# A change to a kernel

A Trainium2 kernel in raw Bass. Each change is traced through the code before it is run; then its result is given, and at the end why.

## The inputs

From the reference program:

~~~python
D_MODEL = 1024
BATCH = 1
SEQ = 512
DEPTH = 2
N_MEM = 256
EPS = 1e-6
POOL_WINDOWS = (2, 4, 8, 16)
POOL_MAX_W = max(POOL_WINDOWS)
POOL_GROUPS = len(POOL_WINDOWS)
POOL_WIDTH = D_MODEL // 2
POOL_GROUP_DIM = POOL_WIDTH // POOL_GROUPS
SGU_WIDTH = D_MODEL // 2
SGU_GROUPS = 4
SGU_GROUP_DIM = SGU_WIDTH // SGU_GROUPS
SGU_CHUNK = 128
EVEN_IN = POOL_WIDTH + 2 * SGU_WIDTH
DIL_HEADS = 8
DIL_HEAD_DIM = 64
DIL_WIDTH = DIL_HEADS * DIL_HEAD_DIM
DIL_PAIRS = ((128, 1), (512, 4), (2048, 16))
DIL_BLOCK = 128
ROPE_THETA = 500000.0
ROPE_DIM = DIL_HEAD_DIM // 4
RET_HEADS = 4
RET_HEAD_DIM = 128
RET_WIDTH = RET_HEADS * RET_HEAD_DIM
RET_CHUNK = 128
RET_THETA = 10000.0
ODD_SIZES = (DIL_WIDTH, DIL_WIDTH, DIL_WIDTH, RET_WIDTH, RET_WIDTH, RET_WIDTH, RET_WIDTH)
ODD_IN = sum(ODD_SIZES)
XATTN_HEADS = 4
XATTN_HEAD_DIM = D_MODEL // XATTN_HEADS
D_FF = -(-8 * D_MODEL // (3 * 256)) * 256
N_EVEN = (DEPTH + 1) // 2
N_ODD = DEPTH // 2
_drawn_inputs = setup_inputs
def setup_inputs(seed: int = 0) -> dict:
    key = jax.random.key(seed)
    ks = iter(jax.random.split(key, 32))
    f32 = jnp.float32
    def normal(shape, fan_in):
        return jax.random.normal(next(ks), shape, f32) * (fan_in ** -0.5)
    def gain(shape):
        return 1.0 + 0.02 * jax.random.normal(next(ks), shape, f32)
    return {
        "x": jax.random.normal(next(ks), (BATCH, SEQ, D_MODEL), f32),
        "mem": jax.random.normal(next(ks), (BATCH, N_MEM, D_MODEL), f32),
        "even_mix_norm": gain((N_EVEN, D_MODEL)),
        "even_w_in": normal((N_EVEN, D_MODEL, EVEN_IN), D_MODEL),
        "pool_w": normal((N_EVEN, POOL_GROUPS, POOL_GROUP_DIM, POOL_GROUP_DIM), POOL_GROUP_DIM),
        "pool_scale": gain((N_EVEN, POOL_WIDTH)),
        "sgu_norm": gain((N_EVEN, SGU_WIDTH)),
        "sgu_w": normal((N_EVEN, SGU_GROUPS, SGU_CHUNK, SGU_CHUNK), SGU_CHUNK),
        "sgu_b": gain((N_EVEN, SGU_GROUPS, SGU_CHUNK)),
        "even_w_out": normal((N_EVEN, POOL_WIDTH + SGU_WIDTH, D_MODEL), POOL_WIDTH + SGU_WIDTH),
        "odd_mix_norm": gain((N_ODD, D_MODEL)),
        "odd_w_in": normal((N_ODD, D_MODEL, ODD_IN), D_MODEL),
        "odd_w_out": normal((N_ODD, DIL_WIDTH + RET_WIDTH, D_MODEL), DIL_WIDTH + RET_WIDTH),
        "xattn_norm": gain((DEPTH, D_MODEL)),
        "mem_norm": gain((DEPTH, D_MODEL)),
        "xattn_wq": normal((DEPTH, D_MODEL, D_MODEL), D_MODEL),
        "xattn_wkv": normal((DEPTH, D_MODEL, 2 * D_MODEL), D_MODEL),
        "xattn_wo": normal((DEPTH, D_MODEL, D_MODEL), D_MODEL),
        "ffn_norm": gain((DEPTH, D_MODEL)),
        "ffn_w_gate_up": normal((DEPTH, D_MODEL, 2 * D_FF), D_MODEL),
        "ffn_w_down": normal((DEPTH, D_FF, D_MODEL), D_FF),
        "final_norm": gain((D_MODEL,)),
    }
def setup_inputs(seed=0):
    import zlib
    import numpy as np
    out = dict(_drawn_inputs(seed))
    spreads = {}
    factors = {'even_mix_norm': 3.057,
     'pool_scale': 4.463,
     'sgu_norm': 8.0,
     'sgu_b': 6.559,
     'odd_mix_norm': 4.555,
     'xattn_norm': 8.0,
     'mem_norm': 8.0,
     'ffn_norm': 3.24,
     'final_norm': 2.754}
    for name, (base, spread) in spreads.items():
        noise = np.random.default_rng([zlib.crc32(name.encode()), seed]).standard_normal(out[name].shape)
        drawn = base * np.exp(spread * noise) if base else spread * noise
        out[name] = __import__('jax').numpy.asarray(drawn.astype(out[name].dtype))
    for name, factor in factors.items():
        out[name] = (out[name] * factor).astype(out[name].dtype)
    return out
~~~

## The kernel

This version passes the check below. Parts that the changes do not touch are left out, as marked.

~~~python
from contextlib import ExitStack
import numpy as np
import concourse.bass as bass
from concourse import mybir
F32 = mybir.dt.float32
F32R = mybir.dt.float32r
ACT = mybir.ActivationFunctionType
ALU = mybir.AluOpType
AX = mybir.AxisListType
P = 128
D = 1024
S = 512
M = 256
KT = D // P
# ... lines 15 to 17 left out
FT = DFF // P
EPS = 1e-6
LAYERS = 2
RING = 4
LEAD = 3
UW = 1024
# ... lines 24 to 31 left out
PLAIN = 4
# ... lines 33 to 38 left out
FOLDS = KT // 2
# ... lines 40 to 42 left out
FOLD_UNIT = {1: 0, 7: 1, 2: 2, 4: 3}
FOLD_SUM = {6: 1, 5: 0, 3: 2}
PLAIN_K = 16
F_DN, F_FOLD, F_END = 2 * FT, 2 * FT + KT, 2 * FT + KT + 4 * FOLDS
KV_UNIT = (0, U_KV + U_MIX0 + U_X + F_END + U_MIX1)
# ... lines 48 to 50 left out
UNITS = F_UNIT[1] + F_END
# ... lines 52 to 54 left out
A_Q, A_XO, A_O, A_X = 0, 8, 16, 24
A_DN, A_F = 2 * PLAIN, 2 * PLAIN + KT
KV_ACC = (0, A_KV + A_MIX0 + A_X + A_F + B_MIX1)
MIX_ACC = (A_KV, KV_ACC[1] - B_MIX1)
X_ACC = (A_KV + A_MIX0, KV_ACC[1] + A_KV)
F_ACC = tuple(a + A_X for a in X_ACC)
# ... lines 61 to 83 left out
    for layer in range(LAYERS):
# ... lines 85 to 116 left out
def program(nc, d):
    who, aux_at = aux_plan()
    with ExitStack() as ctx:
        def sem(name):
            return ctx.enter_context(nc.semaphore(name))
# ... lines 122 to 134 left out
        t_last = at("t_last", 40, [P, UW])
# ... lines 136 to 193 left out
        raw = fixed("raw", [P, RING, UW])
        w_hi = fixed("w_hi", [P, RING, UW], F32R)
        w_lo = fixed("w_lo", [P, RING, UW], F32R)
# ... lines 197 to 200 left out
        t_mid = memT[:, 0:KT // 2, :].rearrange("p a b -> p (a b)")
        t_pre = memT[:, KT // 2:KT, :].rearrange("p a b -> p (a b)")
        fin_g = t_pre
# ... lines 204 to 233 left out
        raw_in = [sem(f"raw_in{i}") for i in range(RING)]
        hi_ready = sem("hi_ready")
        lo_ready = sem("lo_ready")
        unit_used = sem("unit_used")
        acc_done = sem("acc_done")
# ... lines 239 to 283 left out
        bhi_ready = sem("bhi_ready")
        blo_ready = sem("blo_ready")
        s3_ready = sem("s3_ready")
        s_ready = sem("s_ready")
        shi_ready = sem("shi_ready")
        slo_ready = sem("slo_ready")
        product_done = sem("product_done")
        copied = sem("copied")
        quarter_ready = sem("quarter_ready")
        gate_ready = sem("gate_ready")
        up_ready = sem("up_ready")
        ahi_ready = sem("ahi_ready")
        fb_ready = sem("fb_ready")
        fbhi_ready = sem("fbhi_ready")
        fblo_ready = sem("fblo_ready")
# ... lines 299 to 304 stand in the diff
        fcopied = sem("fcopied")
        fquarter_ready = sem("fquarter_ready")
        fold_added = sem("fold_added")
        act_ready = sem("act_ready")
        shifted = sem("shifted")
        rot_half = sem("rot_half")
        rot_ready = sem("rot_ready")
        dhi_ready = sem("dhi_ready")
        dlo_ready = sem("dlo_ready")
        dve_step = sem("dve_step")
        max_ready = sem("max_ready")
        exp_ready = sem("exp_ready")
        p_ready = sem("p_ready")
        rvar_ready = sem("rvar_ready")
        rrstd_ready = sem("rrstd_ready")
# ... lines 320 to 331 left out
        def slot_free(eng, n, i=None):
            ends, count = used[n]
            eng.wait_ge(fold_done if ends == "fold" else product_done if ends is None else acc_done if ends else unit_used,
                        lin(count, i, RING))
# ... lines 336 to 375 left out
        def pair_cols(ring, layer, q):
            n = pair_unit(layer, q) % RING
# ... lines 378 to 392 left out
        def order_of(layer, i):
            return LAST_ORDER if (layer, i) == (LAYERS - 1, FOLDS - 1) else FOLD_ORDER
        def fold_at(layer, i, m):
            return 7 * (FOLDS * layer + i) + order_of(layer, i).index(m) + 1
        def fold_copy_at(layer, i, m):
            return 3 * (FOLDS * layer + i) + {1: 1, 7: 2, 6: 3}[m]
        def fold_quarter_at(layer, i, c):
            order = (11, 21, 22) if (layer, i) == (LAYERS - 1, FOLDS - 1) else (11, 22, 21)
            return 3 * (FOLDS * layer + i) + order.index(c) + 1
        def folded(layer, i):
            return 3 * (FOLDS * layer + i + 1)
        short = {F_UNIT[layer] + F_DN + j for layer in range(LAYERS) for j in range(KT)}
        def unit_cols(n):
            return slice(0, DFF - 2 * UW if n in short else UW)
        def plain_unit(layer, j):
            return F_UNIT[layer] + F_DN + j
        def fold_unit(layer, i, m=1):
            return F_UNIT[layer] + F_FOLD + 4 * i + FOLD_UNIT[m]
        def fold_number(layer, i):
# ... lines 412 to 417 stand in the diff
                e = 3
            return auxs[e] if (i + layer) % 2 else accs[(F_ACC[layer] + A_DN + e) % 4]
        def fold_part(layer, i, m, e):
            return fold_bank(layer, i, m)[:, half(e)]
        def fold_moving(m, k):
            if m in (7, 5, 6):
                return fb_both[:, :, (7, 5, 6).index(m), k, :]
            return fold_both[:, :, k + (0 if m in (1, 4) else KT), half(1 if m in (3, 4) else 0)]
        def fold_tmp(layer, i, c):
            if (layer, i) == (LAYERS - 1, FOLDS - 1):
                return fold_sum_copy(c)
            return tmp[:, 0 if c in (11, 21) else 1, :]
        def fold_sum_copy(c):
            return {11: tmp[:, 2, :], 21: tmp[:, 3, :], 22: rstd_row[:, :]}[c]
        def fold_half(m):
# ... lines 433 to 468 left out
        for layer in range(LAYERS):
# ... lines 470 to 486 left out
            rows_used(F_ACC[layer], 2 * PLAIN)
# ... lines 488 to 490 left out
            rows_used(F_ACC[layer] + A_DN, KT)
            for i in range(FOLDS):
                for m in FOLD_UNIT:
                    used.append(("fold", fold_at(layer, i, m)))
# ... lines 495 to 498 left out
        def _(sp):
            def mem_part(q):
                sp.dma_start(memT[:, 2 * q:2 * q + 2, :], d["mem_t"][:, 2 * q:2 * q + 2, :]).then_inc(mem_in[q + 1], 16)
            def half_unit(j, e):
                c = slice(e * (UW // 2), (e + 1) * (UW // 2))
                sp.dma_start(raw[:, j, c], d["weights"][j, :, c]).then_inc(raw_in[j] if e else first_in[j], 16)
# ... lines 505 to 514 left out
            sp.dma_start(raw[:, 3, :], d["weights"][3]).then_inc(raw_in[3], 16)
            with sp.Fori(1, UNITS // RING) as i:
                for j in range(RING):
                    sp.wait_ge(lo_ready, i * RING + (j - RING + 1))
                    sp.dma_start(raw[:, j, :], d["weights"][bass.ds(i * RING + j, 1)].rearrange("a p n -> p (a n)"))\
                        .then_inc(raw_in[j], 16)
# ... lines 521 to 532 left out
        def _(act):
            def split(n, i=None):
                if n >= UNITS:
                    return
                s = n % RING
                act.wait_ge(raw_in[s], lin(16 * (n // RING + 1), i, 16))
                if n >= RING:
                    slot_free(act, n - RING, i)
                c = unit_cols(n)
                act.activation(w_hi[:, s, c], raw[:, s, c], ACT.Copy).then_inc(hi_ready, 1)
# ... lines 543 to 567 left out
            act.dma_start(raw[:, 0, 0:UW // 2], d["weights"][0, :, 0:UW // 2]).then_inc(first_in[0], 16)
            act.wait_ge(const_set, 4)
            act.activation(warm[:, :], mean_w[:, :], ACT.Copy)
            def half_split(j, e):
                c = slice(e * (UW // 2), (e + 1) * (UW // 2))
                act.wait_ge(raw_in[j] if e else first_in[j], 16)
                act.activation(w_hi[:, j, c], raw[:, j, c], ACT.Copy).then_inc(hi_ready if e else first_hi, 1)
# ... lines 575 to 643 left out
            for g in range(4):
                act.wait_ge(acc_done, a0 + A_POOL + g + 1)
# ... lines 646 to 656 left out
            def cross_attention(layer):
# ... lines 658 to 671 left out
                def parts(h):
                    for e in range(2):
                        t = a0 + A_XO + 2 * h + e
                        act.wait_ge(acc_done, t + 1)
# ... lines 676 to 679 left out
                for j in range(KT):
# ... lines 681 to 687 left out
                    elif j >= 3 and j % 2:
# ... lines 689 to 699 left out
            def ffn(layer):
                u0, a0 = F_UNIT[layer], F_ACC[layer]
                pr0 = layer * PLAIN
                def scaled_input():
                    act.wait_ge(acc_done, a0)
# ... lines 705 to 715 left out
                def pair_hi(q):
                    n = pair_unit(layer, q)
                    act.wait_ge(raw_in[n % RING], 16 * (n // RING + 1))
                    act.wait_ge(s3_ready, PAIRS * layer + q + 1)
                    slot_free(act, n - RING)
                    slot_free(act, n + 1 - RING)
                    act.activation(pair_cols(w_hi, layer, q), pair_cols(raw, layer, q), ACT.Copy).then_inc(hi_ready, 2)
# ... lines 723 to 748 left out
                        act.wait_ge(product_done, product_at(layer, PAIRS - 1, 3))
                        act.wait_ge(up_ready, third_at(layer, PAIRS - 1, 3))
                    else:
                        act.wait_ge(fb_ready, 4 * layer + {7: 1, 5: 2, 6: 3, 4: 4}[m])
                    act.activation(fold_high(m), fold_raw(m), ACT.Copy).then_inc(fbhi_ready, 1)
                def fold_hi_part(i, m):
                    n = fold_unit(layer, i, m)
                    act.wait_ge(raw_in[n % RING], 16 * (n // RING + 1))
                    if m == 7:
                        act.wait_ge(third_in, 16 * (fold_number(layer, i) + 1))
                    slot_free(act, n - RING)
                    act.activation(w_hi[:, n % RING, :], raw[:, n % RING, :], ACT.Copy).then_inc(hi_ready, 1)
                def fold_sum_hi(i, m):
                    if i:
# ... lines 763 to 772 stand in the diff
                    act.wait_ge(fold_done, fold_at(layer, i, m))
                    if i:
                        act.wait_ge(fquarter_ready, fold_quarter_at(layer, i - 1, {1: 11, 6: 21, 7: 22}[m]))
                    else:
                        act.wait_ge(quarter_ready, quarters_at(layer, PAIRS - 1))
                    dst = {1: tmp[:, 2, :], 6: tmp[:, 3, :], 7: rstd_row[:, :]}[m]
                    act.activation(dst, fold_bank(layer, i, m)[:, :], ACT.Copy).then_inc(fcopied, 1)
                def down_square(j):
                    norm = 3 * layer + 3
                    act.wait_ge(fold_added, folded(layer, j // 2))
                    if j >= 3:
                        act.wait_ge(sq_added, (KT - 1) * (norm - 1) + j - 2)
                    act.activation(sqsum[:, :] if j == 0 else tmp[:, j % 2, :], hT[:, j, :], ACT.Square).then_inc(sq_ready, 1)
                def next_hi(j):
                    if j == 0:
                        act.wait_ge(fold_done, fold_at(layer, FOLDS - 1, 5))
# ... lines 789 to 814 left out
                for q in range(PAIRS):
# ... lines 816 to 830 left out
                    elif not last:
# ... lines 832 to 856 left out
                for i in range(FOLDS):
                    last = i == FOLDS - 1
                    if last and layer == LAYERS - 1:
                        act.wait_ge(fslo_ready, fold_sums_at(layer, i, 5))
# ... lines 861 to 864 left out
                    elif layer == 0:
                        split(u0 + F_END)
# ... lines 867 to 875 left out
                    elif layer == 0:
                        split(u0 + F_END + 1)
# ... lines 878 to 882 left out
                    elif layer == 0:
                        split(u0 + F_END + 2)
# ... lines 885 to 895 left out
            def last_square(j, e, added):
                act.wait_ge(fold_added, folded(LAYERS - 1, FOLDS - 2) + added)
# ... lines 898 to 908 left out
            def odd_mixer():
                a0, u0 = MIX_ACC[1], MIX_UNIT[1]
                act.wait_ge(acc_done, a0)
# ... lines 912 to 974 left out
                for p in range(DIL_H // 2):
# ... lines 976 to 981 left out
                    act.wait_ge(acc_done, t + 1)
# ... lines 983 to 993 left out
                def head_scale(h):
                    t = a0 + B_R + h
                    act.wait_ge(acc_done, t + 1)
# ... lines 997 to 1020 left out
        def _(pool):
# ... lines 1022 to 1024 left out
            pool.memset(a_pad[:, :, 0:PAD], 0.0).then_inc(const_set, 1)
            pool.wait_ge(const_set, 4)
            def power(dst, src, n):
                pool.tensor_tensor(dst, src, mexp[:, 0:n], ALU.pow).then_inc(rstd_ready, 1)
            def norm_power(norm):
                pool.wait_ge(aux_free_v, freed_v(aux_at["mean", norm]))
                power(rstd_tok[:, :], var_e[:, :], TT)
            def add_squares(norm, tiles=KT, first=1):
                for j in range(first, tiles):
                    n = (KT - 1) * (norm - 1) + j
                    pool.wait_ge(sq_ready, 8 * (norm - 1) + j + 1)
                    if j > 1:
                        pool.wait_ge(sq_added, n - 1)
                    pool.tensor_tensor(sqsum[:, :], sqsum[:, :], tmp[:, j % 2, :], ALU.add).then_inc(sq_added, 1)
            def third_sum(layer, i):
# ... lines 1040 to 1062 stand in the diff
            pool.wait_ge(var_ready, 2)
            power(rstd_tok[:, :], var_e[:, :], TT)
            pool.wait_ge(c0_in, 16 * 5)
            pool.affine_select(out=ws_t[:, :, :], in_=ws_t[:, :, :], compare_op=ALU.is_ge, fill=0.0, base=0,
                               pattern=[[0, 4], [1, P]], channel_multiplier=-1).then_inc(ws_masked, 1)
            steps = 0
            for g, win in enumerate(WINDOWS):
                pool.wait_ge(acc_drained, MIX_ACC[0] + A_A + g + 1)
                if g == 0:
                    pool.wait_ge(var_ready, 3)
                    power(rstd_v[:, :], var_v[:, :], TT)
                if g:
                    pool.wait_ge(win_ready, g)
                src, width = a_pad[:, g, :], 1
                buf = 0
# ... lines 1078 to 1092 left out
            for layer in range(LAYERS):
# ... lines 1094 to 1103 left out
                for norm in (3 * layer + 1, 3 * layer + 2):
                    add_squares(norm)
# ... lines 1106 to 1111 left out
        def _(dve):
# ... lines 1113 to 1117 left out
            def split(n, i=None):
                if n >= UNITS:
                    return
                s = n % RING
                dve.wait_ge(hi_ready, lin(n + 1, i, RING))
                c = unit_cols(n)
                dve.tensor_tensor(w_lo[:, s, c], raw[:, s, c], w_hi[:, s, c].bitcast(F32), ALU.subtract)\
                    .then_inc(lo_ready, 1)
            def acc(t):
                return accs[t % 4]
            def u_lo_part(norm, j, gcol):
                hi, lo = (uf_hi, uf_lo) if norm in (2, 5) else (u_hi, u_lo)
                dve.wait_ge(uhi_ready, 8 * norm + j + 1)
                dve.scalar_tensor_tensor(out=lo[:, j, :], in0=hT[:, j, :], scalar=vecs[:, gcol + j:gcol + j + 1],
                                         in1=hi[:, j, :].bitcast(F32), op0=ALU.mult, op1=ALU.subtract)\
                    .then_inc(u_ready, 1)
            def y_lo_part(j, src, count, ready, scale=None):
                dve.wait_ge(part_hi, count)
                if scale is None:
                    ins = dve.tensor_tensor(y_lo[:, j, :], src, y_hi[:, j, :].bitcast(F32), ALU.subtract)
                else:
                    ins = dve.scalar_tensor_tensor(out=y_lo[:, j, :], in0=src, scalar=scale,
                                                   in1=y_hi[:, j, :].bitcast(F32), op0=ALU.mult, op1=ALU.subtract)
                ins.then_inc(ready, 1)
# ... lines 1142 to 1152 left out
            def scaled(t, dst, sems=None, f=None):
                dve.wait_ge(acc_done, t + 1)
# ... lines 1155 to 1160 left out
            def scaled_tok(t, dst, i):
                dve.wait_ge(acc_done, t + 1)
                dve.tensor_scalar(dst, acc(t)[:, :], rstd_tok[:, i:i + 1], None, ALU.mult).then_inc(acc_drained, 1)
            def mem_lo_part(layer, j):
                c = C_MN + 8 * layer + j
                dve.wait_ge(mhi_ready, 8 * layer + j + 1)
                dve.scalar_tensor_tensor(out=mem_lo[:, j, :], in0=memT[:, j, :], scalar=vecs[:, c:c + 1],
                                         in1=mem_hi[:, j, :].bitcast(F32), op0=ALU.mult, op1=ALU.subtract)\
                    .then_inc(mlo_ready, 1)
            def out_tile(j):
                k = aux_at["out"] + j
                if j == 0:
                    dve.wait_ge(fin_in, 16)
                    dve.wait_ge(fold_done, fold_at(1, FOLDS - 1, 7))
# ... lines 1175 to 1192 left out
            def residual_phase(layer, norm, a0, u0, per, gcol, with_mem=False):
                for j in range(KT):
                    for e in range(per):
                        split(u0 + per * j + e + LEAD)
                    dve.wait_ge(acc_done, a0 + j + 1)
# ... lines 1198 to 1205 left out
            def kv_drain(layer, o):
                t = KV_ACC[layer] + o
                j = kv_tile_of(layer, o)
                dve.wait_ge(acc_done, t + 1)
# ... lines 1210 to 1215 left out
            def kv_lo_parts(layer, n):
                for o in kv_split_due(layer, n):
                    j = kv_tile_of(layer, o)
                    dve.wait_ge(kvhi_ready, A_KV * layer + o + 1)
                    dve.tensor_tensor(kv_tile(j, xk_lo, xv_lo), kv_tile(j, xk, xv),
                                      kv_tile(j, xk_hi, xv_hi).bitcast(F32), ALU.subtract).then_inc(kvlo_ready, 1)
            def half_split(j, e):
                c = slice(e * (UW // 2), (e + 1) * (UW // 2))
                dve.wait_ge(hi_ready if e else first_hi, j + 1)
                dve.tensor_tensor(w_lo[:, j, c], raw[:, j, c], w_hi[:, j, c].bitcast(F32), ALU.subtract)\
                    .then_inc(lo_ready if e else first_lo, 1)
# ... lines 1227 to 1275 left out
            def pooled(g):
# ... lines 1277 to 1279 left out
                dve.scalar_tensor_tensor(out=a_pad[:, g, 2 * PAD:PAD + S], in0=wsum[:, 2, 2 * PAD:PAD + S],
                                         scalar=1.0 / win, in1=a_pad[:, g, 2 * PAD:PAD + S], op0=ALU.mult, op1=ALU.subtract)
                dve.wait_ge(dve_step, n1)
                dve.tensor_tensor(a_pad[:, g, PAD:2 * PAD], tmp[:, 2, 0:PAD], a_pad[:, g, PAD:2 * PAD], ALU.subtract)\
# ... lines 1284 to 1305 left out
            for g in range(4):
                t = a0 + A_SGU + g
                dve.wait_ge(acc_done, t + 1)
# ... lines 1309 to 1320 left out
            def cross_attention(layer):
# ... lines 1322 to 1339 left out
                def q_lo_part(j):
                    dve.wait_ge(qhi_ready, KT * layer + j + 1)
                    dve.tensor_tensor(y_lo[:, j, :], xq[:, j, :], y_hi[:, j, :].bitcast(F32), ALU.subtract)\
                        .then_inc(qlo_ready, 1)
                def turned(h):
                    for k in range(MT):
                        t = aux_at["xt", layer, h] + k
                        dve.wait_ge(pthi_ready, MT * (X_H * layer + h) + k + 1)
                        dve.tensor_tensor(xpt_lo[:, h % 2, k, :], auxs[t % 4][:, :],
                                          xpt_hi[:, h % 2, k, :].bitcast(F32), ALU.subtract).then_inc(aux_free_v, 1)
# ... lines 1350 to 1396 left out
            def ffn(layer):
                norm = 3 * layer + 2
                u0, a0 = F_UNIT[layer], F_ACC[layer]
# ... lines 1400 to 1407 left out
                def b_sum(m):
                    if m == 7:
                        dve.wait_ge(norm_ready, 2 * layer + 2)
                        ins = dve.tensor_tensor(b_raw(7), b22, b12, ALU.subtract)
                    elif m == 5:
                        ins = dve.tensor_tensor(b_raw(5), b11, b12, ALU.subtract)
                    elif m == 6:
                        dve.wait_ge(b_ready, 4 * layer + 2)
                        ins = dve.scalar_tensor_tensor(out=b_raw(6), in0=b_raw(5), scalar=-1.0, in1=b22, op0=ALU.mult,
                                                       op1=ALU.subtract)
                    else:
                        dve.wait_ge(b_ready, 4 * layer + 3)
                        ins = dve.scalar_tensor_tensor(out=b_raw(4), in0=b_raw(6), scalar=-1.0, in1=b21, op0=ALU.mult,
                                                       op1=ALU.subtract)
                    ins.then_inc(b_ready, 1)
                def b_lo_part(m):
                    dve.wait_ge(bhi_ready, 7 * layer + STEP_B[m] + 1)
                    dve.tensor_tensor(b_lo[:, STEP_B[m], :, :], b_raw(m), b_hi[:, STEP_B[m], :, :].bitcast(F32),
                                      ALU.subtract).then_inc(blo_ready, 1)
                def first_sums(q):
                    n, sums = pair_unit(layer, q), s_f[q % 2]
                    x, y = n % RING, (n + 1) % RING
                    dve.wait_ge(raw_in[x], 16 * (n // RING + 1))
                    dve.wait_ge(raw_in[y], 16 * (n // RING + 1))
                    if q >= 2:
                        dve.wait_ge(product_done, product_at(layer, q - 2, 5))
                    i = step(dve.tensor_tensor(sums[:, 0, :], raw[:, y, 0:512], raw[:, y, 512:1024], ALU.add))
                    dve.tensor_tensor(raw[:, y, 512:1024], raw[:, x, 0:512], raw[:, y, 512:1024], ALU.add)\
                        .then_inc(s3_ready, 1)
                    dve.wait_ge(dve_step, i)
                    return step(dve.tensor_tensor(sums[:, 1, :], sums[:, 0, :], raw[:, x, 0:512], ALU.add))
                def last_sum(q, i):
                    n, sums = pair_unit(layer, q), s_f[q % 2]
                    if q >= 2:
                        dve.wait_ge(product_done, product_at(layer, q - 2, 3))
                    dve.wait_ge(dve_step, i)
                    dve.tensor_tensor(sums[:, 2, :], sums[:, 1, :], raw[:, n % RING, 512:1024], ALU.add).then_inc(s_ready, 1)
                def pair_lo(q):
                    dve.wait_ge(hi_ready, pair_unit(layer, q) + 2)
                    dve.tensor_tensor(pair_cols(w_lo, layer, q), pair_cols(raw, layer, q),
                                      pair_cols(w_hi, layer, q).bitcast(F32), ALU.subtract).then_inc(lo_ready, 2)
                def sum_lo(q):
                    dve.wait_ge(shi_ready, PAIRS * layer + q + 1)
                    dve.tensor_tensor(s_lo[q % 2][:, :, :], s_f[q % 2][:, :, :], s_hi[q % 2][:, :, :].bitcast(F32),
                                      ALU.subtract).then_inc(slo_ready, 1)
# ... lines 1453 to 1481 left out
                def act_lo_part(c):
                    dve.wait_ge(ahi_ready, len(ACT_ORDER) * layer + ACT_ORDER.index(c) + 1)
                    dve.tensor_tensor(act_lo[:, 2 * c:2 * c + 2, :], act_f[:, 2 * c:2 * c + 2, :],
                                      act_hi_tiles(2 * c, 2).bitcast(F32), ALU.subtract).then_inc(act_ready, 1)
                def fold_b_sum(m):
                    b11, b12, b21, b22 = [act_f[:, KT * r:KT * r + KT, half(c)] for r in range(2) for c in range(2)]
                    if m == 7:
                        dve.wait_ge(product_done, product_at(layer, PAIRS - 1, 3))
                        dve.wait_ge(up_ready, third_at(layer, PAIRS - 1, 3))
                        ins = dve.tensor_tensor(fold_raw(7), b22, b12, ALU.subtract)
                    elif m == 5:
                        ins = dve.tensor_tensor(fold_raw(5), b11, b12, ALU.subtract)
                    elif m == 6:
                        dve.wait_ge(fb_ready, 4 * layer + 2)
                        ins = dve.scalar_tensor_tensor(out=fold_raw(6), in0=fold_raw(5), scalar=-1.0, in1=b22, op0=ALU.mult,
                                                       op1=ALU.subtract)
                    else:
                        dve.wait_ge(fb_ready, 4 * layer + 3)
                        ins = dve.scalar_tensor_tensor(out=fold_raw(4), in0=fold_raw(6), scalar=-1.0, in1=b21, op0=ALU.mult,
                                                       op1=ALU.subtract)
                    ins.then_inc(fb_ready, 1)
                def fold_b_lo(m):
                    dve.wait_ge(fb_ready, 4 * layer + 4)
# ... lines 1505 to 1529 stand in the diff
                    dve.tensor_tensor(t_lo[:, FOLD_SUM[m], :], src, t_hi[:, FOLD_SUM[m], :].bitcast(F32), ALU.subtract)\
                        .then_inc(fslo_ready, 1)
                def fold_quarter(i, c):
                    norm = 3 * layer + 3
                    m, of = {11: (2, 1), 21: (4, 6), 22: (5, 7)}[c]
                    if c == 11:
                        if i:
                            dve.wait_ge(sq_added, (KT - 1) * (norm - 1) + 2 * i - 1)
                            dve.wait_ge(fold_added, folded(layer, i - 1))
                        else:
                            dve.wait_ge(up_ready, third_at(layer, PAIRS - 1, 3))
                    dve.wait_ge(fold_done, fold_at(layer, i, m))
                    dve.wait_ge(fcopied, fold_copy_at(layer, i, of))
                    if c == 21:
# ... lines 1544 to 1546 left out
                def fold_add(i, c):
# ... lines 1548 to 1550 left out
                    if c in (12, 32):
                        if (layer, i) == (LAYERS - 1, FOLDS - 1) and c == 12:
                            dve.wait_ge(fold_added, folded(layer, i - 1) + 4)
                        m = 3 if c == 12 else 5
                        dve.wait_ge(fold_done, fold_at(layer, i, m))
                        parts = [fold_part(layer, i, m, h) for h in range(2)]
                    elif c == 20:
                        dve.wait_ge(fquarter_ready, fold_quarter_at(layer, i, 21))
                        out, op = out.rearrange("p (a t) -> p a t", a=2), ALU.subtract
                        parts = [tmp[:, 0:2, half(h)] for h in range(2)]
                    else:
                        dve.wait_ge(fquarter_ready, fold_quarter_at(layer, i, c))
                        op = ALU.add if c == 11 else ALU.subtract
                        if c == 11:
                            dve.wait_ge(acc_drained, a0 + A_DN + KT)
# ... lines 1566 to 1569 left out
                def down_tile(j):
                    t = a0 + A_DN + j
                    dve.wait_ge(acc_done, t + 1)
                    dve.tensor_tensor(hT[:, j, :], hT[:, j, :], acc(t)[:, :], ALU.add).then_inc(acc_drained, 1)
                for f in range(PLAIN):
# ... lines 1575 to 1593 left out
                    dve.wait_ge(acc_done, t + 1)
# ... lines 1595 to 1600 left out
                    if f == 2:
# ... lines 1602 to 1604 left out
                        last_sum(0, i)
                    if f == 3:
                        b_lo_part(5)
                    dve.wait_ge(acc_done, t + 2)
                    dve.tensor_tensor(act_f[:, f, :], acc(t + 1)[:, :], rstd_row[:, :], ALU.mult)                        .then_inc(acc_drained, 1)
                    if f == 3:
                        i = first_sums(1)
                        last_sum(1, i)
# ... lines 1613 to 1615 left out
                for q in range(PAIRS):
# ... lines 1617 to 1622 left out
                    else:
                        if q:
                            last_sum(q + 1, i)
# ... lines 1626 to 1658 left out
                split(u0 + F_DN + 6)
                fold_b_lo(1)
                down_tile(3)
                split(u0 + F_DN + 7)
                fold_b_lo(7)
                down_tile(4)
                fold_lo_part(0, 1)
                fold_lo_part(0, 7)
                down_tile(5)
                fold_mid(0)
                fold_b_lo(6)
                down_tile(6)
                fold_lo_part(0, 2)
                down_tile(7)
                fold_sum_lo(0, 6)
# ... lines 1674 to 1680 stand in the diff
                fold_add(0, 11)
                fold_sum_lo(0, 3)
# ... lines 1683 to 1690 stand in the diff
                fold_lo_part(1, 2)
# ... lines 1692 to 1698 stand in the diff
                        fold_lo_part(i + 1, 1)
# ... lines 1700 to 1710 stand in the diff
                    if last:
                        split(u0 + F_END + 2)
                    fold_quarter(i, 22)
                    if not last:
# ... lines 1715 to 1734 stand in the diff
                if layer == LAYERS - 1:
                    i = FOLDS - 1
                    for j in range(TURNED - 1):
                        out_tile(j)
                    fold_quarter(i, 11)
                    fold_add(i, 11)
                    out_tile(TURNED - 1)
                    fold_quarter(i, 21)
                    fold_add(i, 21)
                    last_var(0)
                    fold_quarter(i, 22)
                    fold_add(i, 22)
                    fold_add(i, 32)
                    last_scaled(0, range(3))
                    fold_add(i, 12)
# ... lines 1750 to 1753 left out
            def odd_mixer():
# ... lines 1755 to 1764 left out
                def dil_lo_part(r):
                    dve.wait_ge(dhi_ready, r + 1)
                    hi, lo = dil_parts(r)
                    dve.tensor_tensor(lo[:, r % 4, :], turned_d[:, r % 3, :], hi[:, r % 4, :].bitcast(F32), ALU.subtract)\
# ... lines 1769 to 1880 left out
                def head_stats(h):
                    t = a0 + B_R + h
                    dve.wait_ge(acc_done, t + 1)
# ... lines 1884 to 1927 left out
        def _(pe):
# ... lines 1929 to 1935 left out
            def weights_in(n, i=None):
                pe.wait_ge(lo_ready, lin(n + 1, i, RING))
            def rows_unit(n, t, x_h, x_l, i=None, before=None, k0=0, kn=KT, last=True):
                out = accs[t % 4][:, 0:x_h.shape[2]]
                s = n % RING
# ... lines 1941 to 1949 left out
                ins.then_inc(acc_done if last else unit_used, 1)
            def cols_units(n0, t0, x_h, x_l, tiles, before=None, after=None):
                for q in range(4):
                    n = n0 + q
                    s = n % RING
# ... lines 1955 to 1958 left out
                    for kk in range(2):
# ... lines 1960 to 1965 left out
                        for m in range(tiles):
# ... lines 1967 to 1973 left out
                            if k == KT - 1:
                                ins.then_inc(acc_done, 1)
# ... lines 1976 to 2034 left out
            for g in range(4):
# ... lines 2036 to 2038 left out
                pe.matmul(accs[t % 4][:, :], pool_w[:, g, :], a_pad[:, g, PAD:PAD + S], start=True, stop=True)\
                    .then_inc(acc_done, 1)
            pe.wait_ge(vn_ready, TT)
            pe.wait_ge(ws_masked, 1)
            for g in range(4):
# ... lines 2044 to 2048 left out
                ins.then_inc(acc_done, 1)
            def out_unit(u0, t0, j, k0, k1, before=None):
                n, t = u0 + j, t0 + j
                s = n % RING
# ... lines 2053 to 2061 left out
                if k1 == KT:
                    ins.then_inc(acc_done, 1)
# ... lines 2064 to 2074 left out
            def cross_attention(layer):
# ... lines 2076 to 2100 left out
                def values(h, halves=(0, 1)):
                    pe.wait_ge(aux_free_v, freed_v(aux_at["xt", layer, h] + 1))
                    for e in halves:
# ... lines 2104 to 2109 left out
                        ins.then_inc(acc_done, 1)
# ... lines 2111 to 2132 left out
            def turn_out(j):
                k = aux_at["out"] + j
                aux_free(pe, k)
                pe.wait_ge(fold_added, folded(1, FOLDS - 2))
# ... lines 2137 to 2140 left out
            def last_sum(e, squares, first=False, last=False):
                k = aux_at["mean", 6, e]
                for i in range(2):
                    tok = slice((2 * e + i) * P, (2 * e + i + 1) * P)
                    ins = pe.matmul(auxs[k % 4][:, i:i + 1], squares[:, tok], mean_w[:, :], start=first and i == 0,
                                    stop=last and i == 1)
                return ins
# ... lines 2148 to 2155 left out
            def first_half_sum():
                aux_free(pe, aux_at["mean", 6, 0])
                pe.wait_ge(sq_added, (KT - 1) * 5 + KT - 3)
                last_sum(0, sqsum, first=True)
                pe.wait_ge(sq_ready, 8 * 5 + KT)
                last_sum(0, tmp[:, 0, :])
                last_sum(0, tmp[:, 1, :], last=True).then_inc(aux_done, 1)
            def second_half_sum():
                pe.wait_ge(sq_ready, 8 * 5 + KT + 2)
                last_sum(1, tmp[:, 0, :], last=True).then_inc(aux_done, 1)
                last_row(1)
            def ffn(layer):
                norm = 3 * layer + 2
                u0, a0 = F_UNIT[layer], F_ACC[layer]
                def product(q, m):
                    half_unit, sums = {1: 0, 2: 1, 4: 2, 7: 3}, {5: 0, 6: 1, 3: 2}
                    if m in half_unit:
                        n, c = pair_unit(layer, q) + half_unit[m] // 2, half_unit[m] % 2 * 512
                        hi, lo = [w[:, n % RING, c:c + 512] for w in (w_hi, w_lo)]
# ... lines 2175 to 2179 left out
                    if m == 1:
                        pe.wait_ge(lo_ready, pair_unit(layer, q) + 2)
# ... lines 2182 to 2200 left out
                        pe.matmul(out, hi[:, w], x_h, start=(k == 0 and m in (1, 2, 7)), stop=False, skip_group_check=True)
                        pe.matmul(out, hi[:, w], x_l, start=False, stop=False, skip_group_check=True)
                        ins = pe.matmul(out, lo[:, w], x_h, start=False, stop=(k == 3), skip_group_check=True)
                    ins.then_inc(product_done, 1)
                def first_unit(k):
                    pe.wait_ge(u_ready, 8 * norm + k + 1)
                    if k == 5:
                        mean(norm)
                def second_unit(k):
                    if k == 4:
                        row(norm)
                for n in range(2 * PLAIN):
                    rows_unit(u0 + n, a0 + n, uf_hi, uf_lo, before={0: first_unit, 1: second_unit}.get(n))
                for q, m in pair_steps():
                    product(q, m)
# ... lines 2216 to 2222 stand in the diff
                        hi, lo = [w[:, FOLD_SUM[m], :] for w in (t_hi, t_lo)]
                    out = fold_bank(layer, i, m)
                    if i == 0:
                        pe.wait_ge(fblo_ready, 7 * layer + FOLD_ORDER.index(m) + 1)
                    if m in (1, 7, 2) and i < 2 and (i + layer) % 2 == 0:
                        pe.wait_ge(acc_drained, a0 + A_DN + {1: 5, 7: 6, 2: 7}[m])
                    if m == 1:
                        if i >= 2:
                            pe.wait_ge(fold_added, folded(layer, i - 2))
                        elif (i + layer) % 2:
                            pe.wait_ge(quarter_ready, quarters_at(layer, PAIRS - 1))
                    if m == 6:
                        pe.wait_ge(fcopied, fold_copy_at(layer, i, 1))
                    if m == 4:
                        pe.wait_ge(fcopied, fold_copy_at(layer, i, 7))
                    if m == 5:
                        pe.wait_ge(fcopied, fold_copy_at(layer, i, 6))
                    alone = (layer, i) == (LAYERS - 1, FOLDS - 1)
                    if m == 3 and alone:
                        pe.wait_ge(acc_drained, a0 + A_DN + KT)
                    elif m == 3:
# ... lines 2244 to 2252 left out
                    ins.then_inc(fold_done, 1)
                def down_part(j, k0, k1):
                    t, n = a0 + A_DN + j, plain_unit(layer, j)
                    s = n % RING
# ... lines 2257 to 2269 left out
                    if k1 == FT:
                        ins.then_inc(acc_done, 1)
# ... lines 2272 to 2277 left out
                for i in range(FOLDS):
                    if (layer, i) == (LAYERS - 1, FOLDS - 1):
# ... lines 2280 to 2282 left out
                if layer == LAYERS - 1:
                    i = FOLDS - 1
# ... lines 2285 to 2293 left out
                    def in_last(k):
                        if k == 4:
                            last_row(0)
                        if k == 6:
                            aux_free(pe, aux_at["mean", 6, 1])
                            last_sum(1, sqsum, first=True)
                            pe.wait_ge(sq_ready, 8 * 5 + KT + 1)
                            last_sum(1, tmp[:, 1, :])
                    fold(i, 3, in_last)
                    second_half_sum()
            def odd_mixer():
# ... lines 2305 to 2335 left out
                def values(p):
# ... lines 2337 to 2346 left out
                    ins.then_inc(acc_done, 1)
# ... lines 2348 to 2373 left out
                def half_side(place, k0):
                    r, c = place
                    n, t = u0 + U_RQK + r, a0 + B_D + c
                    s = n % RING
# ... lines 2378 to 2384 left out
                    if k0:
                        ins.then_inc(acc_done, 1)
# ... lines 2387 to 2409 left out
                def ret_values(h):
# ... lines 2411 to 2420 left out
                    ins.then_inc(acc_done, 1)
# ... lines 2422 to 2431 left out
                for name, h in RET_ORDER:
                    if name == "rs":
                        ret_scores(h)
                    elif name == "rv":
# ... lines 2436 to 2478 left out
def weight_units(w):
# ... lines 2480 to 2495 left out
    for layer in range(LAYERS):
# ... lines 2497 to 2519 left out
        for i in range(FOLDS):
# ... lines 2521 to 2525 left out
def kernel(**inputs):
# ... lines 2527 to 2536 left out
    arrays["weights"] = weight_units(w)
# ... lines 2538 to 2559 left out
~~~

## The check

Each version is built for the chip and then run in the instruction-level simulator with its race detector on. The run must end, and the outputs must be finite and agree with the reference within bounds. A version can fail by a data race, a semaphore race, a deadlock, NaN or inf, wrong values, a read of memory that it has not written, or a refusal by the build. The simulator fills memory that was never written with NaN and refuses most reads of bytes that still belong to an earlier tile. The race detector takes semaphore waits and drains, with what follows from them, as order. Queue order serves between TensorE's matmuls and transposes, except in the row-tile case below; on another engine it does not order a compute instruction's write after an earlier compute instruction's read, whatever the distance. It also counts as data races, when nothing orders them, two engines on one PSUM bank and 32-partition quadrant, reads included; two matmuls from different row tiles of one tiling mode into one bank and quadrant; and two Pool instructions in which different Q7 cores both read or both write the same 16 partitions, the cores being counted from each operand's start partition. A wait on an engine's compute instruction covers its earlier compute instructions. Most reads of SBUF or PSUM bytes last written under another tensor's name are refused, padding included.

## Change 1, to the kernel above

~~~diff
--- before.py
+++ after.py
@@ -299,6 +299,8 @@
         pre_in = sem("pre_in")
         third_in = sem("third_in")
         mem_again = sem("mem_again")
+        fold_lo = sem("fold_lo")
+        mid_ready = sem("mid_ready")
         fshi_ready = sem("fshi_ready")
         fslo_ready = sem("fslo_ready")
         fold_done = sem("fold_done")
@@ -412,6 +414,10 @@
             return FOLDS * layer + i
         def fold_sums_at(layer, i, m):
             return 3 * fold_number(layer, i) + {6: 1, 5: 2, 3: 3}[m]
+        def fold_lo_at(layer, i, m):
+            return 4 * fold_number(layer, i) + FOLD_UNIT[m] + 1
+        def mid_at(layer, i):
+            return (FOLDS - 1) * layer + i
         def fold_bank(layer, i, m):
             e = {2: 2, 4: 1, 7: 1}.get(m, 0)
             if m == 3 and (layer, i) == (LAYERS - 1, FOLDS - 1):
@@ -763,10 +769,12 @@
                         act.wait_ge(fold_done, fold_at(layer, i - 1, m))
                     else:
                         act.wait_ge(acc_done, a0 + A_DN + KT)
-                    if m == 5:
-                        act.wait_ge(pre_in, 32 * (fold_number(layer, i) + 1))
+                    if m == 6 and i:
+                        act.wait_ge(mid_ready, mid_at(layer, i))
+                    elif m == 5 and i == 0:
+                        act.wait_ge(pre_in, 32 * (layer + 1))
                     else:
-                        act.wait_ge(lo_ready, fold_unit(layer, i, 1 if m == 6 else 4) + 1)
+                        act.wait_ge(lo_ready, fold_unit(layer, i, 4 if m == 3 else 7) + 1)
                     src = {6: t_mid, 5: t_pre, 3: t_last[:, :]}[m]
                     act.activation(t_hi[:, FOLD_SUM[m], :], src, ACT.Copy).then_inc(fshi_ready, 1)
                 def fold_copy(i, m):
@@ -1040,23 +1048,43 @@
                 x, y = [fold_unit(layer, i, m) for m in (1, 7)]
                 pool.wait_ge(raw_in[y % RING], 16 * (y // RING + 1))
                 pool.dma_start(raw[:, y % RING, :], d["weights"][x], accum_op=ALU.add).then_inc(third_in, 16)
-            def first_sum(layer, i):
-                n = fold_number(layer, i)
-                if n:
-                    pool.wait_ge(fslo_ready, fold_sums_at(layer, i, 5) - 3)
-                pool.dma_start(t_pre, d["weights"][fold_unit(layer, i, 7)]).then_inc(pre_in, 16)
-                pool.wait_ge(pre_in, 32 * n + 16)
-                pool.dma_start(t_pre, d["weights"][fold_unit(layer, i, 4)], accum_op=ALU.add).then_inc(pre_in, 16)
+            def first_sum(layer):
+                pool.dma_start(t_pre, d["weights"][fold_unit(layer, 0, 7)]).then_inc(pre_in, 16)
+                pool.wait_ge(pre_in, 32 * layer + 16)
+                pool.dma_start(t_pre, d["weights"][fold_unit(layer, 0, 4)], accum_op=ALU.add).then_inc(pre_in, 16)
+            def pre_sum(layer, i):
+                pool.wait_ge(mid_ready, mid_at(layer, i))
+                pool.wait_ge(fold_lo, fold_lo_at(layer, i, 7))
+                pool.wait_ge(fslo_ready, fold_sums_at(layer, i - 1, 5))
+                x = fold_unit(layer, i, 1)
+                pool.wait_ge(raw_in[x % RING], 16 * (x // RING + 1))
+                pool.tensor_tensor(t_pre, t_mid, raw[:, x % RING, :], ALU.subtract).then_inc(lo_ready, 2)
+            def last_sum(layer, i):
+                if i:
+                    pool.wait_ge(fold_done, fold_at(layer, i - 1, 3))
+                else:
+                    pool.wait_ge(acc_done, F_ACC[layer] + A_DN + KT)
+                x = fold_unit(layer, i, 2)
+                pool.wait_ge(lo_ready, x)
+                pool.wait_ge(fold_lo, fold_lo_at(layer, i, 4))
+                pool.wait_ge(raw_in[x % RING], 16 * (x // RING + 1))
+                pool.tensor_tensor(t_last[:, :], t_mid, raw[:, x % RING, :], ALU.add).then_inc(lo_ready, 2)
             def down_sums(layer):
                 norm = 3 * layer + 3
                 pool.wait_ge(prod_ready, PLAIN * (layer + 1))
-                first_sum(layer, 0)
+                if layer:
+                    pool.wait_ge(fslo_ready, fold_sums_at(layer - 1, FOLDS - 1, 5))
+                first_sum(layer)
                 third_sum(layer, 0)
+                last_sum(layer, 0)
+                third_sum(layer, 1)
                 for i in range(1, FOLDS):
-                    third_sum(layer, i)
-                    first_sum(layer, i)
-                    if i >= 2:
-                        add_squares(norm, 2 * i - 2, max(1, 2 * i - 4))
+                    pre_sum(layer, i)
+                    last_sum(layer, i)
+                    if i + 1 < FOLDS:
+                        third_sum(layer, i + 1)
+                    if i < FOLDS - 1:
+                        add_squares(norm, 2 * i, max(1, 2 * i - 2))
                 add_squares(norm, KT if layer == 0 else KT - 2, KT - 4)
             pool.wait_ge(var_ready, 1)
             power(rstd_m[:, :], var_m[:, :], MT)
@@ -1505,25 +1533,24 @@
                     dve.wait_ge(fbhi_ready, 7 * layer + FOLD_B.index(m) + 1)
                     hi = fold_high(m).bitcast(F32)
                     dve.tensor_tensor(fold_low(m), fold_raw(m), hi, ALU.subtract).then_inc(fblo_ready, 1)
-                def fold_lo_part(i, m, ready=0):
+                def fold_lo_part(i, m):
                     n = fold_unit(layer, i, m)
                     dve.wait_ge(hi_ready, n + 1)
                     ins = dve.tensor_tensor(w_lo[:, n % RING, :], raw[:, n % RING, :], w_hi[:, n % RING, :].bitcast(F32),
                                             ALU.subtract)
-                    if ready:
-                        ins.then_inc(lo_ready, ready)
-                def fold_mid(i, ready=2):
-                    dve.wait_ge(pre_in, 32 * (fold_number(layer, i) + 1))
-                    if fold_number(layer, i):
+                    ins.then_inc(fold_lo, 1)
+                def fold_mid(i):
+                    n = fold_number(layer, i)
+                    if n:
                         dve.wait_ge(fshi_ready, fold_sums_at(layer, i, 6) - 3)
-                    dve.tensor_tensor(t_mid, t_pre, raw[:, fold_unit(layer, i, 1) % RING, :], ALU.add).then_inc(lo_ready, ready)
-                def fold_last(i):
-                    if i:
-                        dve.wait_ge(fold_done, fold_at(layer, i - 1, 3))
+                    x, y, z = [fold_unit(layer, i, m) for m in (1, 7, 4)]
+                    if i == 0:
+                        dve.wait_ge(pre_in, 32 * (layer + 1))
+                        dve.tensor_tensor(t_mid, t_pre, raw[:, x % RING, :], ALU.add).then_inc(lo_ready, 2)
                     else:
-                        dve.wait_ge(acc_done, a0 + A_DN + KT)
-                    dve.wait_ge(lo_ready, fold_unit(layer, i, 1) + 1)
-                    dve.tensor_tensor(t_last[:, :], t_mid, raw[:, fold_unit(layer, i, 2) % RING, :], ALU.add)                        .then_inc(lo_ready, 2)
+                        dve.wait_ge(third_in, 16 * (n + 1))
+                        dve.wait_ge(raw_in[z % RING], 16 * (z // RING + 1))
+                        dve.tensor_tensor(t_mid, raw[:, y % RING, :], raw[:, z % RING, :], ALU.add).then_inc(mid_ready, 1)
                 def fold_sum_lo(i, m):
                     dve.wait_ge(fshi_ready, fold_sums_at(layer, i, m))
                     src = {6: t_mid, 5: t_pre, 3: t_last[:, :]}[m]
@@ -1674,7 +1701,6 @@
                 fold_sum_lo(0, 5)
                 fold_b_lo(2)
                 fold_lo_part(0, 4)
-                fold_last(0)
                 fold_b_lo(5)
                 fold_b_lo(4)
                 fold_quarter(0, 11)
@@ -1683,8 +1709,8 @@
                 fold_b_lo(3)
                 fold_quarter(0, 22)
                 fold_lo_part(1, 1)
-                fold_mid(1, 1)
-                fold_lo_part(1, 7, 1)
+                fold_lo_part(1, 7)
+                fold_mid(1)
                 fold_quarter(0, 21)
                 fold_add(0, 20)
                 fold_add(0, 12)
@@ -1692,7 +1718,6 @@
                 fold_sum_lo(1, 6)
                 fold_sum_lo(1, 5)
                 fold_lo_part(1, 4)
-                fold_last(1)
                 for i in range(1, FOLDS):
                     last = i == FOLDS - 1
                     if not last:
@@ -1700,11 +1725,11 @@
                         fold_sum_lo(i, 3)
                         fold_lo_part(i + 1, 7)
                     else:
-                        if layer == 0:
-                            split(u0 + F_END)
                         fold_sum_lo(i, 3)
                         if layer:
                             break
+                        dve.wait_ge(lo_ready, u0 + F_END)
+                        split(u0 + F_END)
                         split(u0 + F_END + 1)
                     fold_quarter(i, 11)
                     fold_add(i, 11)
@@ -1715,20 +1740,19 @@
                         fold_mid(i + 1)
                         fold_lo_part(i + 1, 2)
                         fold_sum_lo(i + 1, 6)
-                        fold_sum_lo(i + 1, 5)
                     else:
                         for k in range(3):
                             u_lo_part(3, k, C_ODD)
                     fold_quarter(i, 21)
                     fold_add(i, 20)
                     if not last:
-                        fold_lo_part(i + 1, 4)
+                        fold_sum_lo(i + 1, 5)
                     else:
                         for k in range(3, 6):
                             u_lo_part(3, k, C_ODD)
                     fold_add(i, 12)
                     if not last:
-                        fold_last(i + 1)
+                        fold_lo_part(i + 1, 4)
                     else:
                         u_lo_part(3, 6, C_ODD)
                         u_lo_part(3, 7, C_ODD)
@@ -2216,7 +2240,7 @@
                 def fold(i, m, at_k=None):
                     if m in FOLD_UNIT:
                         n = fold_unit(layer, i, m)
-                        pe.wait_ge(lo_ready, n + 1)
+                        pe.wait_ge(fold_lo, fold_lo_at(layer, i, m))
                         hi, lo = [w[:, n % RING, :] for w in (w_hi, w_lo)]
                     else:
                         pe.wait_ge(fslo_ready, fold_sums_at(layer, i, m))
~~~

### Trace

**Step 1. Hunks in order.**
- New semaphores `fold_lo`, `mid_ready`.
- New counts: `fold_lo_at = 4*n + FOLD_UNIT[m] + 1`, `mid_at = 3*layer + i`.
- ACT `fold_sum_hi`: the waits before `t_mid`, `t_pre`, `t_last` are read.
- Pool: `first_sum` only for fold 0; new `pre_sum` (writes `t_pre`) and `last_sum` (writes `t_last`), each adding 2 to `lo_ready`; `third_sum` and `add_squares` move.
- DVE: `fold_lo_part` always increments `fold_lo`; `fold_mid` has a new form for i >= 1; `fold_last` is gone.
- DVE call order: `fold_mid(1)` after both low parts, `fold_sum_lo(i+1, 5)` and `fold_lo_part(i+1, 4)` later, a `lo_ready` wait before `split(u0 + F_END)`.
- PE `fold`: waits `fold_lo` instead of `lo_ready`.

**Step 2. Values.** `third_sum` adds unit 1 into the raw slot of unit 7, so raw7 = W7+W1. The new `t_mid` is raw7 + raw4 = W7+W1+W4, as the old `t_pre` + raw1 gave. `pre_sum` forms `t_mid` - raw1 = W7+W4, the old `t_pre`; `last_sum` forms `t_mid` + raw2, the old `t_last`. Only fp32 rounding differs. All operands are SBUF F32 starting at partition 0, so Pool may read them and each Q7 core keeps its own partitions.

**Step 3. Counts of `lo_ready`.** Let b be fold i's first unit. In fold 0, `fold_mid(0)` gives b+2 and Pool `last_sum(0)` gives b+4. In folds 1 to 3, `pre_sum` gives b+2 and `last_sum` b+4. The total per fold stays 4. Can two engines' increments cross? `last_sum(0)` waits `lo_ready >= x` with x = b+2, so it follows DVE's. In between, DVE adds nothing to `lo_ready`. `pre_sum(i)` waits `mid_ready`, whose `fold_mid` waited for raw unit b+3; SP loads that after `lo_ready >= b`, which is `last_sum(i-1)`. After fold 3 of layer 0, `dve.wait_ge(lo_ready, u0 + F_END)` stands before DVE's next +1. Each level therefore has one possible source.

**Step 4. Counts of the others.** Low parts run 1, 7, 2, 4 in folds 0 and 1 and in the loop (1, `fold_sum_lo(i,3)`, 7, mid, 2, then 4 at the end), matching `FOLD_UNIT` 0, 1, 2, 3. `mid_ready` rises three times a layer: 1, 2, 3, then 4, 5, 6. `pre_in` now gets 32 a layer; the printed waits are `32*(layer+1)` and `32*layer+16`. `third_sum` still runs four times: 0, 1, then 2 and 3.

**Step 5. Is a raw slot refilled while still read?** Slots of units 1 and 7 go free at `pre_sum`'s +2. It reads raw1 itself, waits `mid_ready` (raw7 read), and waits `fold_lo` for 7, which covers both low parts and, through `hi_ready`, ACT's copies. Slots 2 and 4 go free at `last_sum`'s +2: it reads raw2 and waits `fold_lo` for 4, a DVE instruction later than `fold_mid` and the low part of 2. In fold 0 `fold_mid(0)` follows both low parts on DVE, and a wait on it covers them.

**Step 6. Does `fold_mid(i)` overwrite `t_mid` too early?** Earlier readers are ACT's sum 6, DVE's `fold_sum_lo(i-1,6)`, and Pool's two sums. The ACT one has the `fshi_ready` wait. `dve.wait_ge(raw_in[z % RING], ...)` with z = b+3 needs SP to have seen `lo_ready >= b`, hence `last_sum(i-1)` complete, and Pool's earlier `pre_sum`. That `last_sum` waited `fold_lo` for 4 of i-1, which DVE issues after `fold_sum_lo(i-1,6)` for folds 0, 1 and later. Thus even the DVE read is covered by semaphores, without relying on queue order.

**Step 7. `t_pre` and `t_last`.** `pre_sum(i)` waits `fslo_ready` for sum 5 of i-1, so ACT's and DVE's reads are over; for i = 1 it also covers `fold_mid(0)`'s read and the DMA. For i >= 1 ACT's sum 5 waits b+2, in fold 0 it waits `pre_in`, and sum 3 waits b+4, after their writers. `last_sum(i)` waits `fold_done` of 3 in i-1, past PE, hence past the low and high parts of `t_last`. At i = 0 it also waits `acc_done` and a late DVE `fold_lo`, so prior DVE users of the overlay are covered. Waits lost with `fold_last` reappear there.

**Step 8. Does Pool deadlock?** `last_sum(0)` needs the low part of (0,4), which DVE issues before anything needing `last_sum(0)`. `third_sum(1)` now follows it; ACT's high part of (1,7) waits for that, but (0,4)'s high part comes earlier by the `hi_ready` counts. ACT's full order is left out. `fold_mid(1)` needs raw b+7, which needs `lo_ready >= b+4`, again `last_sum(0)`. No circle appears.

**Step 9. Squares.** New slices: i=1 gives j=1, i=2 gives j=2, 3, then j from 4. None is missed or doubled. `fold_quarter(1,11)` needs sq_added 1, (2,11) needs 3, (3,11) needs 5. Could Pool block in j=1 before `pre_sum(2)` while ACT waits for `pre_sum(2)`? `fold_mid(2)` follows `fold_quarter(1,11)` on DVE, which needs that square; the former ACT order already had to issue it before sum 6 of fold 2, so before sum 5. The same holds for j=3 and fold 3.

**Step 10. Moved DVE calls.** `fold_sum_lo(2,5)` needs `pre_sum(2)`, which needs mid(2), low part 7 and sum 5 of fold 1, all earlier. `fold_lo_part(2,4)` now follows `fold_add(1,12)`, which needs `fold_done(1,3)`; PE numbers that before fold 2. `last_sum(3)` needs `fold_lo` (3,4), issued at the end of trip i=2, before `fold_quarter(3,11)` needs the final squares. In layer 1 the `break` still follows `fold_sum_lo(3,3)`.

**Step 11. Reload of `memT`.** The line refilling `t_mid` after layer 0 is left out. The former `fold_last(3)` read `t_mid` too, so that reload had to be ordered behind this unit's `lo_ready` or something later; whether it still covers Pool is not shown.

**Step 12. Weighing.** No fault appears in the printed lines. The riskiest access is `fold_mid(i)`'s write of `t_mid` after Pool's reads, closed by `dve.wait_ge(raw_in[z % RING], 16 * (z // RING + 1))`. The remaining doubt lies in the hidden ACT order and the reload. The forecast is a pass.

Verdict before the run: it passes the check (chance of passing: 77 in 100).

### Result

The version passed the check. It also gave the right result on a Trainium2 chip.

## Why change 1 passed

A near version failed with a semaphore race:

~~~text
SemaphoreRace: SP (I-14944) waits for semaphore $105 lo_ready >= 119, which can be met by DVE (I-4053) (incremented it to 119) and also by Pool (I-2613) (incremented it to 121): on hardware the wait may pass after either.
~~~

From that version to this one:

~~~diff
--- before.py
+++ after.py
@@ -1726,9 +1726,9 @@
                         fold_lo_part(i + 1, 7)
                     else:
-                        if layer == 0:
-                            split(u0 + F_END)
                         fold_sum_lo(i, 3)
                         if layer:
                             break
+                        dve.wait_ge(lo_ready, u0 + F_END)
+                        split(u0 + F_END)
                         split(u0 + F_END + 1)
                     fold_quarter(i, 11)
~~~

The weak place is `lo_ready`, which DVE and Pool now both increment. Pool's `last_sum(0, 3)` raises it by 2 to `u0 + F_END`; DVE's next increment is the +1 of `split(u0 + F_END)`. In this version `fold_sum_lo(i, 3)` comes first; its high part waits in ACT for the count after `last_sum`. Then `dve.wait_ge(lo_ready, u0 + F_END)` stands directly before the split, so each level has one source.

The near version issued that split before `fold_sum_lo(i, 3)` with no such wait. DVE could then count first: 118 to 119, with Pool's +2 making 121, the two values in the message. The Pool instruction is likely `last_sum`, which the message does not name.

By `i * RING + (j - RING + 1)`, SP's wait for 119 guards the load of unit 122 into the raw slot of unit 118. If 118 is the level after `pre_sum`, as the counts indicate, that slot holds the operand `raw[:, x % RING, :]` of `last_sum`. Passing on DVE's +1 could refill it while Pool still reads; on a chip this is not run.

The deciding rule, drawn from the message: an increment that a wait did not count, and that could meet it in place of a counted one, must be ordered after that wait or after the increments that the wait counted.

The trace in hindsight. The forecast was right. Step 3 decided it: it counted b+2 and b+4 per fold, asked whether the two engines' increments could cross, and closed layer 0's last fold with `dve.wait_ge(lo_ready, u0 + F_END)`. The last weighing named the `t_mid` rewrite as riskiest, while the near version failed at the crossing of step 3. Steps 8 and 9 leaned on the left-out ACT order, and step 11 left open the reload of `memT`; the pass shows neither fails in this check, and the right result on the chip agrees for that run.

To carry over. When part of a semaphore's increments moves to another engine, check every handover, the last trip into the following code included: where the next engine's increment could meet a wait in place of a counted one, it must be ordered after the previous engine's final one, or, for each such wait, after the wait or the increments that it counts.
